# A change to a kernel

A Trainium2 kernel in Tile. Each change is traced through the code before it is run; then its result is given, and at the end why.

## The inputs

From the reference program:

~~~python
D_MODEL = 1024
BATCH = 1
SEQ = 512
DEPTH = 2
GRID_W = 64
CTX_LEN = 256
N_MIXERS = 2
EPS = 1e-6
D_RNN = D_MODEL
RG_BLOCKS = 8
RG_BW = D_RNN // RG_BLOCKS
CONV_W = 4
LRU_C = 8.0
HEAD_DIM = 128
N_HEADS = D_MODEL // HEAD_DIM
N_KV = 2
GROUPS = N_HEADS // N_KV
Q_BLOCK = 128
ROPE_THETA = 10000.0
ROPE_AXIS_DIM = HEAD_DIM // 2
ROPE_NFREQ = ROPE_AXIS_DIM // 2
D_FF = 2816
N_EXPERTS = 8
TOP_K = 2
D_FF_EXPERT = 3584
MOE_BLOCK = 128
N_A = (DEPTH + 1) // 2
N_B = DEPTH // 2
N_DENSE = (DEPTH + 1) // 2
N_MOE = DEPTH // 2
kernel_name = "hybrid_rglru_gqa_moe_diffusion_block"
~~~

The reference program's inputs, by name, type and shape:

~~~text
x: float32 [1, 512, 1024]
c: float32 [1, 1024]
ctx: float32 [1, 256, 1024]
c_ctx: float32 [1024]
ada_w: float32 [2, 1024, 6144]
ada_b: float32 [2, 6144]
norm1_g: float32 [2, 1024]
norm2_g: float32 [2, 1024]
rg_w_in: float32 [1, 1024, 2048]
rg_conv_w: float32 [1, 4, 1024]
rg_conv_b: float32 [1, 1024]
rg_w_a: float32 [1, 2, 8, 128, 128]
rg_b_a: float32 [1, 2, 1024]
rg_w_i: float32 [1, 2, 8, 128, 128]
rg_b_i: float32 [1, 2, 1024]
rg_lam: float32 [1, 2, 1024]
rg_w_out: float32 [1, 1024, 1024]
attn_w_qkv: float32 [1, 1024, 1536]
attn_q_g: float32 [1, 128]
attn_k_g: float32 [1, 128]
attn_w_o: float32 [1, 1024, 1024]
ffn_w1: float32 [1, 1024, 2816]
ffn_w3: float32 [1, 1024, 2816]
ffn_w2: float32 [1, 2816, 1024]
moe_router: float32 [1, 1024, 8]
moe_w1: float32 [1, 8, 1024, 3584]
moe_w3: float32 [1, 8, 1024, 3584]
moe_w2: float32 [1, 8, 3584, 1024]
final_g: float32 [1024]
~~~

## The kernel

This version passes the check below. Parts that the changes do not touch are left out, as marked.

~~~python
from contextlib import ExitStack
import numpy as np
import concourse.bacc as bacc
import concourse.bass as bass
import concourse.tile as tile
from concourse import mybir
from concourse.bass_utils import run_bass_kernel_spmd
F32 = mybir.dt.float32
F32R = mybir.dt.float32r
BF16 = mybir.dt.bfloat16
I32 = mybir.dt.int32
U32 = mybir.dt.uint32
# ... lines 13 to 17 left out
P = 128
D = 1024
# ... lines 20 to 22 left out
T = L + C
# ... lines 24 to 29 left out
CAPS = (192, 160, 160, 144, 128, 128, 128, 128)
# ... lines 31 to 33 left out
def const_tables():
# ... lines 35 to 43 left out
    t[:, C_CAP:C_CAP + 8] = CAPS
# ... lines 45 to 55 left out
for name, n in (("c", 8), ("c_ctx", 8), ("ada_b", 96), ("norm1_g", 16), ("norm2_g", 16), ("rg_conv_w", 32), ("rg_conv_b", 8),
                ("attn_q_g", 1), ("attn_k_g", 1), ("rg_b_a", 16), ("rg_b_i", 16), ("rg_lam", 16)):
    COLS[name] = (sum(n for _, n in COLS.values()), n)
# ... lines 59 to 69 left out
class Net:
    def __init__(self, tc, I, out, ctx, dbg=None):
        self.tc, self.nc, self.I, self.out, self.ctx = tc, tc.nc, I, out, ctx
        self.dbg = dbg or {}
    def pool(self, stack, name, bufs, **kw):
        kw.setdefault("reuse_waits", "tile")
        return stack.enter_context(self.tc.tile_pool(name=name, bufs=bufs, **kw))
# ... lines 77 to 87 left out
    def ptile(self, name="ps"):
        return self.pp.tile([P, 1024], F32, tag="ps", name=name)
# ... lines 90 to 106 left out
    def load(self, src, a, b):
# ... lines 108 to 110 left out
        if isinstance(src, (list, tuple)):
            n = b // len(src)
            for i, s in enumerate(src):
# ... lines 114 to 120 left out
    def mm3(self, ps, terms, segs, first=True, last=True):
        mm = self.nc.tensor.matmul
        n = len(terms)
        for i, (wh, wl, xh, xl) in enumerate(terms):
            for s, e, v in segs:
                mm(ps[:, s:e], wh, xh[v][:, s - v * L:e - v * L], start=(first and i == 0), stop=False)
            for s, e, v in segs:
                mm(ps[:, s:e], wh, xl[v][:, s - v * L:e - v * L], start=False, stop=False)
            for s, e, v in segs:
                mm(ps[:, s:e], wl, xh[v][:, s - v * L:e - v * L], start=False, stop=(last and i == n - 1))
    def stream(self, tag, dt, name):
        return [self.big.tile([P, KT, n], dt, tag=f"{tag}{v}", name=f"{name}{v}") for v, n in enumerate((L, C))]
# ... lines 133 to 135 left out
    def start(self):
        nc, I, ctx = self.nc, self.I, self.ctx
# ... lines 138 to 146 left out
        nc.sync.dma_start(self.prm, I["columns"])
# ... lines 148 to 170 left out
    def tokens(self, pool, t, bufs):
        xi = pool.tile([P, D], F32, tag="xi", name="xi", bufs=bufs)
        self.nc.sync.dma_start(xi, self.I["x"][0, t * P:(t + 1) * P] if t < 4 else self.I["ctx"][0, (t - 4) * P:(t - 3) * P])
        return xi
    def load_z(self, ss, t):
        V, S = self.nc.vector, self.nc.scalar
        x = self.tokens(self.st, t, 3)
        junk = self.st.tile([P, D], F32, tag="junk", name="junk")
        S.activation(junk, x, AF.Square, accum_out=ss[:, t, 0:1])
        S.activation(ss[:, t, 1:2], ss[:, t, 0:1], AF.Sqrt, bias=self.eps, scale=1.0 / D)
        V.reciprocal(ss[:, t, 1:2], ss[:, t, 1:2])
        V.tensor_scalar(x, x, ss[:, t, 1:2], None, op0=ALU.mult)
        self.turn(self.zT, x, t)
    def turn(self, dst, src, t):
        nc = self.nc
        ps = self.ptile("xps")
# ... lines 187 to 192 left out
    def first_norm(self, k):
        V, S = self.nc.vector, self.nc.scalar
        A, B = self.A[0][:, 0], self.mod(0, 0)
        for v in range(2):
            z, hi, lo = self.zT[v][:, k], self.HH[v][:, k], self.HL[v][:, k]
            V.tensor_scalar(z, z, A[:, k, v:v + 1], B[:, k, v:v + 1], op0=ALU.mult, op1=ALU.add)
            S.activation(hi, z, AF.Copy)
            V.tensor_tensor(lo, z, hi.bitcast(F32), op=ALU.subtract)
    def ada(self, l, t, m=4, before=None, tags=None):
        nc = self.nc
        w = self.I["ada_w"][l].rearrange("(k p) n -> p k n", p=P)[:, :, t * P:(t + m) * P]
        n = m * P
        ps = self.sp.tile([P, 512], F32, tag="sm", name="aps")[:, :n]
# ... lines 206 to 221 left out
        sums = self.arow.tile([P, 4, 2], F32, tag="asum", name="asum", bufs=2)[:, :m]
        nc.vector.tensor_reduce(sums, pt.rearrange("p (b k v) -> p b v k", b=m, k=4)[:, :, 0:2], axis=AX.X, op=ALU.add)
        self.columns(l, t, m, sums, 2)
    def columns(self, l, t, m, sums, nv):
# ... lines 226 to 228 left out
        nc.vector.tensor_tensor(dst, sums, bias.unsqueeze(2).to_broadcast((P, m, nv)), op=ALU.add)
        for which, c, name in ((0, 1, "norm1_g"), (1, 4, "norm2_g")):
            if t // 8 == c:
                g = self.cols(name)[:, 8 * l + t % 8:8 * l + t % 8 + m]
                nc.vector.scalar_tensor_tensor(self.A[l][:, which, t % 8:t % 8 + m, 0:nv], dst, 1.0,
                                               g.unsqueeze(2).to_broadcast((P, m, nv)), op0=ALU.add, op1=ALU.mult)
    def ada_v(self, l, chunk, pool):
        nc = self.nc
        V = nc.vector
        w = self.I["ada_w"][l].rearrange("(k p) n -> p k n", p=P)
        nv = 2 if l == 0 or chunk < 4 else 1
        acc = pool.tile([P, 2, 512], F32, tag="aacc", name="aacc", bufs=1)
        for h in range(4):
            raw = pool.tile([P, 2, 512], F32, tag="araw", name="araw", bufs=2)
# ... lines 243 to 252 left out
        ps = self.sp.tile([P, 512], F32, tag="sm", name="aps")
# ... lines 254 to 272 left out
    def spread(self, r, n, pool):
        nc = self.nc
        ps = self.ptile("rs")
        for t in range(n // P):
            nc.tensor.transpose(ps[:, t * P:(t + 1) * P], r[:, t:t + 1].to_broadcast((P, P)), self.ident)
# ... lines 278 to 280 left out
    def norm(self, l, which, seg, pool, out=None, full=None, between=None, tags=None):
# ... lines 282 to 286 left out
        acc = pool.tile([P, n], F32, tag=tacc, name="acc", bufs=2 if tags else 1)
# ... lines 288 to 292 left out
        r = self.inv_rms_cols(acc, n, D, pool)
# ... lines 294 to 314 left out
        V = nc.vector
# ... lines 316 to 320 left out
        V.tensor_tensor(x, x, lam, op=ALU.min)
        V.tensor_scalar(x, x, -87.0, None, op0=ALU.max)
        V.tensor_scalar(n, x, 1.4426950408889634, None, op0=ALU.mult)
# ... lines 324 to 328 left out
        V.tensor_scalar(q, f, c[0], None, op0=ALU.mult)
        for k in c[1:]:
            V.scalar_tensor_tensor(q, q, k, f, op0=ALU.add, op1=ALU.mult)
        V.tensor_scalar(q, q, 1.0, None, op0=ALU.add)
        V.tensor_scalar(n, n, 127.0, 8388608.0, op0=ALU.add, op1=ALU.mult)
        V.tensor_copy(ni, n)
        V.tensor_tensor(y, q, ni.bitcast(F32), op=ALU.mult)
        V.tensor_scalar(q, y, 2.0, None, op0=ALU.add)
        V.reciprocal(q, q)
        V.tensor_tensor(y, y, q, op=ALU.mult)
        V.tensor_tensor(u, y, y, op=ALU.mult)
# ... lines 340 to 342 left out
        V.tensor_scalar(q, q, 1.0, 2.0, op0=ALU.add, op1=ALU.mult)
        V.tensor_tensor(q, q, y, op=ALU.mult)
        V.tensor_scalar(x, lam, -1.0, 0.0, op0=ALU.mult, op1=ALU.max)
        V.tensor_tensor(q, q, x, op=ALU.add)
        self.n4, self.p4, self.hba, self.hbi = t("n4"), t("p4"), t("hba"), t("hbi")
        V.tensor_scalar(self.n4, q, -4.0, None, op0=ALU.mult)
        V.tensor_scalar(self.p4, q, 4.0, None, op0=ALU.mult)
# ... lines 350 to 354 left out
    def fetch_in(self, c):
        win = self.I["rg_w_in"][0].rearrange("(k p) n -> p k n", p=P)
        return self.load([win[:, :, o + c * P:o + (c + 1) * P] for o in (0, D)], 8, 256)
    def rglru(self):
        nc, tc, I = self.nc, self.tc, self.I
        V, S = nc.vector, nc.scalar
        cw, cb = self.cols("rg_conv_w"), self.cols("rg_conv_b")
        SC, PADW = 517, 774
        wo = I["rg_w_out"][0].rearrange("(k p) n -> p k n", p=P)
        us = {}
        def out_part(i, ks, first, last, ps=None, segs=SEGS):
# ... lines 366 to 381 left out
        with ExitStack() as st:
# ... lines 383 to 389 left out
            def fetch(c):
                u = self.fetch_in(c) if c else self.win0
                gw = two.tile([P, 2, 2, P], F32, tag="gw", name="gw", bufs=3)
                for i, n in enumerate(("rg_w_a", "rg_w_i")):
                    nc.sync.dma_start(gw[:, i], I[n][0, :, c].rearrange("d i o -> i d o"))
                return u, gw
            def front(c):
# ... lines 397 to 405 left out
                S.activation(xb[:, 2:2 + L], px[:, 0:L], AF.Copy)
                S.activation(xb[:, SC:SC + C], px[:, L:T], AF.Copy)
                cv = one.tile([P, PADW - 3], F32, tag="cv", name="cv")
                S.activation(cv, xb[:, 0:771], AF.Identity, bias=cb[:, c:c + 1], scale=cw[:, c:c + 1])
# ... lines 410 to 424 left out
                S.activation(gel, pg[:, :T], AF.Gelu_apprx_tanh)
# ... lines 426 to 430 left out
            for c in range(KT):
                if c + 2 < KT:
                    blocks[c + 2] = fetch(c + 2)
                if c + 1 < KT:
                    nxt = front(c + 1)
# ... lines 436 to 438 left out
                for d in range(2):
# ... lines 440 to 442 left out
                    for i, b, dst in ((0, self.hba, th), (1, self.hbi, ti)):
                        pa = self.ptile("pa")
                        for j, (g, x) in enumerate(gw):
                            for s, e, _ in SEGS:
                                nc.tensor.matmul(pa[:, s:e], g[:, i, d], x[:, s:e], start=(j == 0), stop=(j == len(gw) - 1))
                        S.activation(dst, pa[:, :T], AF.Tanh, bias=b[:, dc:dc + 1], scale=0.5)
                    ths.append(th)
                    tis.append(ti)
                if c == KT - 2:
# ... lines 452 to 454 left out
                    for v, n in enumerate(("xt", "ctxt")):
                        for h in (0, 4):
                            nc.sync.dma_start(self.xT[v][:, h:h + 4], I[n].rearrange("(k p) t -> p k t", p=P)[:, h:h + 4])
# ... lines 458 to 468 left out
                for d in range(2):
# ... lines 470 to 474 left out
                    S.activation(a, th, AF.Exp, bias=n4, scale=n4)
                    S.activation(th, th, AF.Tanh, bias=p4, scale=p4)
                    S.activation(a2, a, AF.Square)
# ... lines 478 to 480 left out
                for d in range(2):
                    S.activation(vv[d], vv[d], AF.Sqrt, scale=0.25)
# ... lines 483 to 499 left out
                if c + 1 < KT:
                    xc, gel, gw = nxt
# ... lines 502 to 521 left out
    def open_ffn(self):
# ... lines 523 to 526 left out
        self.u1 = self.load(self.I["ffn_w1"][0].rearrange("(k p) n -> p k n", p=P)[:, :, 0:256], 8, 256)
        self.turns = [self.wst] * 2
    def ffn(self):
        self.cuts = 4
        nc, I = self.nc, self.I
        w1 = I["ffn_w1"][0].rearrange("(k p) n -> p k n", p=P)
        w3 = I["ffn_w3"][0].rearrange("(k p) n -> p k n", p=P)
        w2 = I["ffn_w2"][0].rearrange("(f p) n -> p f n", p=P)
# ... lines 535 to 537 left out
        with self.ffn_stack:
            mod = self.pool(self.ffn_stack, "mod", 2)
            mods = (x for c in range(12) for x in self.ada_v(1, c, mod))
            for ch in range(nch):
# ... lines 542 to 545 left out
                def up(segs, f):
# ... lines 547 to 550 left out
                    sg = hp.tile([P, T], F32, tag="sg", name="sg")
                    nc.scalar.activation(sg[:, a:e], p1[:, a:e], AF.Silu)
                    self.mm3(p3, self.lin_terms(u3, cc), segs)
                    nc.vector.tensor_tensor(sg[:, a:e], p3[:, a:e], sg[:, a:e], op=ALU.mult)
                    self.split(hh[:, f, a:e], hl[:, f, a:e], sg[:, a:e])
                def down(segs):
                    for c in range(KT):
                        cc = slice(c * P, (c + 1) * P)
                        ps = self.ptile("py")
                        self.mm3(ps, [(u2[0][:, f, cc], u2[1][:, f, cc], [hh[:, f, s:e] for s, e, _ in SEGS],
                                       [hl[:, f, s:e] for s, e, _ in SEGS]) for f in range(2)], segs)
# ... lines 562 to 566 left out
                def second():
                    w = self.load(w2[:, 2 * ch:2 * ch + 2, :], 2, 1024)
                    if end:
                        for _ in mods:
                            pass
                    return w
                for segs in ((lat, con) if ch == 0 else (con, lat) if end else (SEGS,)):
# ... lines 574 to 582 left out
                    if end and segs is lat:
                        self.turns, self.wn = [self.wst] * 2, 0
                        wa = I["attn_w_qkv"][0].rearrange("(k p) n -> p k n", p=P)
# ... lines 586 to 589 left out
    def attention(self):
        nc, I = self.nc, self.I
        V, S, mm = nc.vector, nc.scalar, nc.tensor.matmul
        w = I["attn_w_qkv"][0].rearrange("(k p) n -> p k n", p=P)
        LAT = SEGS[:1]
        with ExitStack() as st:
# ... lines 596 to 598 left out
            nc.gpsimd.dma_start(rope, I["rope"])
# ... lines 600 to 608 left out
            def rotary(dst, src, scale=None):
                y = two.tile([P, L], F32, tag="rt", name="rt")
                for a in range(0, P, 32):
                    b = a ^ 32
                    S.activation(y[a:a + 32], src[b:b + 32], AF.Copy, scale=1.0 if scale is None else scale[b:b + 32])
# ... lines 614 to 621 left out
            def value(t):
# ... lines 623 to 625 left out
                for k in range(KT):
# ... lines 627 to 629 left out
                    mm(ps[:, 0:256], xh, uv[0][:, k], start=(k == 0), stop=False)
                    mm(ps[:, 0:256], xl, uv[0][:, k], start=False, stop=False)
                    mm(ps[:, 0:256], xh, uv[1][:, k], start=False, stop=(k == 7))
# ... lines 633 to 637 left out
            def query(h, ps, pn, then=None):
# ... lines 639 to 643 left out
                S.activation(sq, ps[:, 0:L], AF.Square)
                def sums():
                    for t in range(4):
                        mm(pn[:, t:t + 1], sq[:, t * P:(t + 1) * P], self.ones[:, 0:1], start=True, stop=True)
                    V.tensor_copy(ru[:, h], pn[:, 0:4])
                    if then:
                        then()
                later.append(sums)
                rotary(Q[:, h], ps[:, 0:L], qg)
            def root(h, n):
                r = ru[:, h:h + n]
                S.activation(r, r, AF.Sqrt, bias=self.eps, scale=1.0 / P)
# ... lines 656 to 664 left out
            krs = [two.tile([P, T], F32, tag="p", name="kr") for _ in range(2)]
            sqs = Q[:, 4:7].rearrange("p a b -> p (a b)")
            def keys(g, ps, s, e):
                S.activation(sqs[:, g * T + s:g * T + e], ps, AF.Square)
                S.activation(krs[g][:, s:e], ps, AF.Copy, scale=self.cols("attn_k_g"))
            pc = small("pkc")
            for g in range(2):
                for i, (wh, wl, xh, xl) in enumerate(tk[g]):
                    for j, (a, b) in enumerate(((wh, xh), (wh, xl), (wl, xh))):
                        mm(pc[:, g * C:(g + 1) * C], a, b[1], start=(i == j == 0), stop=(i == KT - 1 and j == 2))
# ... lines 675 to 679 left out
            pks = [self.ptile("pk") for _ in range(2)]
# ... lines 681 to 713 left out
            def score(i):
# ... lines 715 to 723 left out
                for s, e, _ in SEGS:
                    mm(ps[:, s:e], QH, KH[:, g, s:e], start=True, stop=False)
                for s, e, _ in SEGS:
                    mm(ps[:, s:e], QH, KL[:, g, s:e], start=False, stop=False)
                for s, e, _ in SEGS:
                    mm(ps[:, s:e], QL, KH[:, g, s:e], start=False, stop=True)
            def soft(i):
# ... lines 731 to 740 left out
                S.activation(p, ps[:, :T], AF.Exp, bias=sc[:, 1:2], scale=r, accum_out=sc[:, 2:3])
                if i % 2 == 0:
                    sums[i // 2] = two.tile([P, 2], F32, tag="sums", name="sums", bufs=3)
# ... lines 744 to 751 left out
            def values(n, half):
# ... lines 753 to 755 left out
                if half == 0:
                    outs[n] = pop.tile([P, 512], F32, tag="po", name="po")
                    for t in range(2):
                        nc.tensor.transpose(outs[n][:, 256 + t * P:256 + (t + 1) * P], sums[n][:, t:t + 1].to_broadcast((P, P)), self.ident)
                po, rr = outs[n][:, 0:256], outs[n][:, 256:512]
                for j in range(3 * half, 3 * half + 3):
                    mm(po, VH[:, j, gs], pTh[:, j], start=(j == 0), stop=False)
                    mm(po, VH[:, j, gs], pTl[:, j], start=False, stop=False)
                    mm(po, VL[:, j, gs], pTh[:, j], start=False, stop=(j == 5))
                if half:
                    us = slice(256 * u, 256 * u + 256)
                    o = two.tile([P, 512], F32, tag="rt", name="ov")
                    S.activation(o[:, 256:512], rr, AF.Copy)
# ... lines 769 to 797 left out
        wo = I["attn_w_o"][0].rearrange("(k p) n -> p k n", p=P)
# ... lines 799 to 808 left out
    def route(self):
        nc, I, tc = self.nc, self.I, self.tc
        V, S, mm = nc.vector, nc.scalar, nc.tensor.matmul
        LAT = SEGS[:1]
        self.dram = dp = self.pool(self.ctx, "dram", 1, space=DRAM)
        self.h2d = dp.tile([L, D], F32, name="h2d")
        self.xd = dp.tile([L + P, D], F32, name="xd")
        self.tabd = dp.tile([NX, 16], F32, name="tabd")
        ct = self.ct
        with ExitStack() as st:
# ... lines 819 to 821 left out
            nc.gpsimd.dma_start(rraw, I["moe_router"][0].rearrange("(k p) e -> p k e", p=P))
# ... lines 823 to 827 left out
            def rows(src, dst, j):
# ... lines 829 to 831 left out
                ht = two.tile([P, D], F32, tag="ht", name="ht", bufs=3)
                S.activation(ht, ps, AF.Copy)
                nc.sync.dma_start(dst[j * P:(j + 1) * P, :], ht)
            def logits(parts, i):
                pl = self.sp.tile([P, 512], F32, tag="sm", name="plog")
                for k in range(KT):
                    for x in parts:
                        mm(pl[0:16, 0:C], rt[:, k], x[:, k], start=(k == 0 and x is parts[0]), stop=(k == KT - 1 and x is parts[1]))
# ... lines 840 to 868 left out
            self.keep = kp = self.pool(self.ctx, "keep", 1, side="right")
            self.dump("lg", lg)
            mx = one.tile([P, 4, 8], F32, name="mx")
            mi = one.tile([P, 4, 8], U32, name="mi")
            for j in range(4):
                V.max(mx[:, j], lg[:, j])
                V.max_index(mi[:, j], mx[:, j], lg[:, j])
            ix = one.tile([P, 4, 2], F32, name="ix")
            V.tensor_copy(ix, mi[:, :, 0:2])
            gate = self.gate = kp.tile([P, 4, 2], F32, name="gate")
            V.tensor_tensor(gate[:, :, 0], mx[:, :, 0], mx[:, :, 1], op=ALU.subtract)
            S.activation(gate[:, :, 1], gate[:, :, 0], AF.Tanh, scale=0.5)
            V.tensor_scalar(gate[:, :, 0], gate[:, :, 1], 0.5, 0.5, op0=ALU.mult, op1=ALU.add)
            V.tensor_scalar(gate[:, :, 1], gate[:, :, 1], -0.5, 0.5, op0=ALU.mult, op1=ALU.add)
            i8 = ct[:, C_I8:C_I8 + 8]
            E = self.E = [kp.tile([P, 4, 8], F32, name=f"E{k}") for k in range(2)]
            for k in range(2):
                V.tensor_tensor(E[k], i8.unsqueeze(1).to_broadcast((P, 4, 8)), ix[:, :, k:k + 1].to_broadcast((P, 4, 8)), op=ALU.is_equal)
            M = one.tile([P, 4, 8], F32, name="M")
            V.tensor_tensor(M, E[0], E[1], op=ALU.add)
            Mb = one.tile([P, 4, 8], BF16, name="Mb")
            V.tensor_copy(Mb, M)
            Mp = one.tile([P, 5, 8], F32, name="Mp")
            V.memset(Mp[:, 0], 0.0)
            for j in range(4):
                V.tensor_tensor(Mp[:, j + 1], Mp[:, j], M[:, j], op=ALU.add)
            Mpb = one.tile([P, 5, 8], BF16, name="Mpb")
            V.tensor_copy(Mpb, Mp)
            Ub = one.tile([P, P], BF16, name="Ub")
            V.tensor_copy(Ub, ct[:, C_U:C_U + P])
            oneb = one.tile([P, P], BF16, name="oneb")
            V.memset(oneb, 1.0)
            pc = self.sp.tile([P, 512], F32, tag="sm", name="pc")
            mm(pc[:, 0:32], Ub, Mb.rearrange("p j e -> p (j e)"), start=True, stop=False)
            mm(pc[:, 0:32], oneb, Mpb[:, 0:4].rearrange("p j e -> p (j e)"), start=False, stop=True)
            mm(pc[:, 32:40], oneb, Mpb[:, 4], start=True, stop=True)
            pos = one.tile([P, 4, 8], F32, name="pos")
            V.tensor_copy(pos, pc[:, 0:32].rearrange("p (j e) -> p j e", j=4))
            cnt = self.cnt = kp.tile([P, 8], F32, name="cnt")
            V.tensor_copy(cnt, pc[:, 32:40])
            key = one.tile([P, 8], F32, name="key")
            V.scalar_tensor_tensor(key, cnt, 8.0, i8, op0=ALU.mult, op1=ALU.subtract)
            w8 = one.tile([P, 8, 8], F32, name="w8")
            sq8 = (P, 8, 8)
            V.tensor_tensor(w8, key.unsqueeze(1).to_broadcast(sq8), key.unsqueeze(2).to_broadcast(sq8), op=ALU.is_gt)
            rank = one.tile([P, 8], F32, name="rank")
            V.tensor_reduce(rank, w8, axis=AX.X, op=ALU.add)
            R = self.R = kp.tile([P, 8, 8], F32, name="R")
            V.tensor_tensor(R, rank.unsqueeze(1).to_broadcast(sq8), i8.unsqueeze(2).to_broadcast(sq8), op=ALU.is_equal)
            eid = self.eid = kp.tile([P, 8], F32, name="eid")
            V.tensor_tensor(w8, R, i8.unsqueeze(1).to_broadcast(sq8), op=ALU.mult)
            V.tensor_reduce(eid, w8, axis=AX.X, op=ALU.add)
            pm = one.tile([P, 4, 8], F32, name="pm")
            V.scalar_tensor_tensor(pm, pos, 1.0, M, op0=ALU.add, op1=ALU.mult)
            big = one.tile([P, 4, 8, 8], F32, name="big")
            self.posr = kp.tile([P, 4, 8], F32, name="posr")
            for j in range(4):
                V.tensor_tensor(big[:, j], R, pm[:, j].unsqueeze(1).to_broadcast(sq8), op=ALU.mult)
            V.tensor_reduce(self.posr, big, axis=AX.X, op=ALU.add)
            self.iota = kp.tile([P, 192], BF16, name="iota")
            V.tensor_copy(self.iota, ct[:, C_IOTA:C_IOTA + 192])
            self.tokid = kp.tile([P, 4, 3], BF16, name="tokid")
            V.tensor_copy(self.tokid, ct[:, C_TOK:C_TOK + 16].rearrange("p (j v) -> p j v", v=4)[:, :, 0:3])
    def rank_gates(self):
        V, kp, E, gate = self.nc.vector, self.keep, self.E, self.gate
        big = kp.tile([P, 4, 8, 8], F32, name="gbig")
        pm = kp.tile([P, 4, 8], F32, name="gpm")
        self.gater = kp.tile([P, 4, 8], F32, name="gater")
        V.tensor_tensor(pm, E[0], gate[:, :, 0:1].to_broadcast((P, 4, 8)), op=ALU.mult)
        V.tensor_tensor(E[1], E[1], gate[:, :, 1:2].to_broadcast((P, 4, 8)), op=ALU.mult)
        V.tensor_tensor(pm, pm, E[1], op=ALU.add)
        for j in range(4):
            V.tensor_tensor(big[:, j], self.R, pm[:, j].unsqueeze(1).to_broadcast((P, 8, 8)), op=ALU.mult)
# ... lines 942 to 955 stand in the diff
        V.tensor_reduce(cntr, w8, axis=AX.X, op=ALU.add)
        V.tensor_tensor(cntr, cntr, ct[:, C_CAP:C_CAP + 8], op=ALU.subtract)
        nb = kp.tile([P, 8], F32, name="nb")
        V.tensor_scalar(nb, cntr, 0.0, None, op0=ALU.is_gt)
        for b in (128.0, 256.0):
            V.scalar_tensor_tensor(nb, cntr, b, nb, op0=ALU.is_gt, op1=ALU.add)
        cum = kp.tile([P, 9], F32, name="cum")
        V.memset(cum[:, 0:1], 0.0)
        for r in range(8):
            V.tensor_tensor(cum[:, r + 1:r + 2], cum[:, r:r + 1], nb[:, r:r + 1], op=ALU.add)
        self.nbi = kp.tile([P, 1], I32, name="nbi")
        V.tensor_copy(self.nbi, cum[:, 8:9])
        shp = (P, NX, 8)
        i16 = ct[:, C_IOTA:C_IOTA + NX]
        ib = i16.unsqueeze(2).to_broadcast(shp)
        V.tensor_tensor(W[0], ib, cum[:, 0:8].unsqueeze(1).to_broadcast(shp), op=ALU.is_gt)
        V.tensor_tensor(W[1], ib, cum[:, 1:9].unsqueeze(1).to_broadcast(shp), op=ALU.is_gt)
        V.tensor_tensor(tab[:, :, 0:8], W[0], W[1], op=ALU.subtract)
        V.tensor_tensor(W[0], ib, cum[:, 0:8].unsqueeze(1).to_broadcast(shp), op=ALU.subtract)
        V.tensor_scalar(W[0], W[0], 1.0, 128.0, op0=ALU.subtract, op1=ALU.mult)
        V.tensor_tensor(W[0], W[0], ct[:, C_CAP:C_CAP + 8].unsqueeze(1).to_broadcast(shp), op=ALU.add)
        V.tensor_tensor(W[0], W[0], tab[:, :, 0:8], op=ALU.mult)
        V.tensor_reduce(tab[:, :, 8], W[0], axis=AX.X, op=ALU.add)
# ... lines 979 to 991 stand in the diff
        out = []
        for h in range(2):
            if bycol:
                r, m = raw[:, :, h * b // 2:(h + 1) * b // 2], a
            else:
                r, m = raw[:, h * a // 2:(h + 1) * a // 2], a // 2
            hi, lo = (self.ms.tile([P, 1024], F32R, tag=t, name=t, bufs=5)[:, :a * b // 2].rearrange("p (a b) -> p a b", a=m)
                      for t in ("hi", "lo"))
            self.split(hi, lo, r)
            out.append((hi, lo))
        return out
    def gather(self, slot, places, n):
        nc = self.nc
        V = nc.vector
        sel = self.mo2.tile([P, 4, 192], BF16, tag="sel", name="sel")
        for j in range(4):
            V.tensor_scalar(sel[:, j, :n], self.iota[:, :n], places[:, j:j + 1], None, op0=ALU.is_equal)
        gxs = []
        ids = self.mo2.tile([P, 2, 2], I32, tag=f"ids{slot}", name="ids")
        idf = self.mo2.tile([P, 2, 8], F32, tag=f"idf{slot}", name="idf")
        for q, (a, m) in enumerate(((0, P), (P, n - P))):
            if m <= 0:
                continue
            ps = self.tr.tile([P, 512], F32, tag="tr", name="pid")
            for j in range(4):
                nc.tensor.matmul(ps[:m, 0:3], sel[:, j, a:a + m], self.tokid[:, j], start=(j == 0), stop=(j == 3))
            f, o = idf[:m, q], ids[:m, q]
            V.tensor_copy(f[:, 0:3], ps[:m, 0:3])
            V.tensor_tensor(f[:, 0:1], f[:, 0:1], f[:, 1:2], op=ALU.add)
            V.tensor_copy(o[:, 0:1], f[:, 0:1])
            gx = self.mo2.tile([P, D], F32, tag="gx", name="gx", bufs=3)
            nc.gpsimd.indirect_dma_start(out=gx[:m], out_offset=None, in_=self.h2d[:, :],
                                         in_offset=bass.IndirectOffsetOnAxis(ap=o[:, 0:1], axis=0))
            c = self.ct[:m, C_EMPTY:C_EMPTY + 2]
            V.tensor_scalar(f[:, 2:3], f[:, 2:3], c[:, 1:2], c[:, 0:1], op0=ALU.mult, op1=ALU.add)
            V.tensor_tensor(o[:, 1:2], f[:, 0:1], f[:, 2:3], op=ALU.add)
            gxs.append((gx, a, m))
        return dict(n=n, slot=slot, sel=sel, ids=ids, idf=idf, gxs=gxs)
    def weights(self, X, e):
        I = self.I
        X["w1"], X["w3"] = (I[n][0][bass.ds(e, 1)].rearrange("o (k p) n -> p (o k) n", p=P) for n in ("moe_w1", "moe_w3"))
        X["w2"] = I["moe_w2"][0][bass.ds(e, 1)].rearrange("o (f p) n -> p (o f) n", p=P)
    def gates(self, X, gates):
        V = self.nc.vector
        val = self.mo2.tile([P, 4, 3], BF16, tag="val", name="val")
        res = self.mo2.tile([P, 2, 4], F32, tag="res", name="res")
        V.tensor_copy(val[:, :, 0], gates)
        V.tensor_tensor(res[:, 0], gates, val[:, :, 0], op=ALU.subtract)
        V.tensor_copy(val[:, :, 1], res[:, 0])
        V.tensor_tensor(res[:, 1], res[:, 0], val[:, :, 1], op=ALU.subtract)
        V.tensor_copy(val[:, :, 2], res[:, 1])
        for q, (gx, a, m) in enumerate(X["gxs"]):
            ps = self.tr.tile([P, 512], F32, tag="tr", name="pgt")
            for j in range(4):
                self.nc.tensor.matmul(ps[:m, 0:3], X["sel"][:, j, a:a + m], val[:, j], start=(j == 0), stop=(j == 3))
            f = X["idf"][:m, q]
            V.tensor_copy(f[:, 3:6], ps[:m, 0:3])
            V.tensor_tensor(f[:, 3:4], f[:, 3:4], f[:, 4:5], op=ALU.add)
            V.tensor_tensor(f[:, 6:7], f[:, 3:4], f[:, 5:6], op=ALU.add)
    def gathered(self, X):
        n = X["n"]
        XG = X["XG"] = self.mo1.tile([P, KT, 2 * n], F32R, tag=f"XG{X['slot']}", name="XG")
        for gx, a, m in X["gxs"]:
            for k0 in (0, 4):
                pt = self.tr.tile([P, 512], F32, tag="tr", name="pgx")
                for k in range(4):
                    self.nc.tensor.transpose(pt[:, k * m:(k + 1) * m], gx[:m, (k0 + k) * P:(k0 + k + 1) * P], self.ident[:m, :m])
                pv = pt[:, :4 * m].rearrange("p (k t) -> p k t", k=4)
                self.split(XG[:, k0:k0 + 4, a:a + m], XG[:, k0:k0 + 4, n + a:n + a + m], pv)
            yield
    def flush(self):
# ... lines 1063 to 1067 left out
    def hidden(self, X):
        X["HT"] = self.mo1.tile([P, FE // P, 2 * P], F32R, tag=f"HT{X['slot']}", name="HT")
        for ch in range(FE // 512):
            yield from self.hidden_512(X, ch)
    def hidden_512(self, X, ch):
        nc = self.nc
        V, S, mm = nc.vector, nc.scalar, nc.tensor.matmul
        xh, xl = X["XG"][:, :, 0:P], X["XG"][:, :, P:2 * P]
        both = self.psum()
        sg = self.mo2.tile([P, 512], F32, tag="sg", name="sg")
        for wi, w in enumerate((X["w1"], X["w3"])):
            ps = both[:, wi]
            for h in range(2):
                for i, (hi, lo) in enumerate(self.unit2(w[:, 4 * h:4 * h + 4, ch * 512:(ch + 1) * 512], 4, 512)):
                    for k in range(2):
                        kk = 4 * h + 2 * i + k
                        mm(ps, xh[:, kk], hi[:, k], start=(kk == 0), stop=False)
                        mm(ps, xl[:, kk], hi[:, k], start=False, stop=False)
                        mm(ps, xh[:, kk], lo[:, k], start=False, stop=(kk == 7))
                    if i == 0:
                        self.flush()
                if h == 1 and wi == 0:
                    S.activation(sg, ps, AF.Silu)
                if h == 1 and wi == 1:
                    V.tensor_tensor(sg, ps, sg, op=ALU.mult)
                    self.pending.append(lambda: self.transposed(X, ch, sg))
                yield
    def transposed(self, X, ch, sg):
        pt = self.tr.tile([P, 512], F32, tag="tr", name="pht")
        for k in range(4):
            self.nc.tensor.transpose(pt[:, k * P:(k + 1) * P], sg[:, k * P:(k + 1) * P], self.ident)
        HT = X["HT"][:, 4 * ch:4 * ch + 4]
        self.split(HT[:, :, 0:P], HT[:, :, P:2 * P], pt.rearrange("p (k t) -> p k t", k=4))
    def turned(self, ps, w, x, n, first, last):
        mm = self.nc.tensor.matmul
        wh, wl = w
        if first:
            mm(ps[:, 0:2 * n], wh, x, start=True, stop=False)
        mm(ps[:, 0:n], wl, x[:, 0:n], start=False, stop=False)
        if not first:
            mm(ps[:, 0:2 * n], wh, x, start=False, stop=last)
    def both(self, ps, n, tag):
        t = self.mo2.tile([P, 2, 192], F32, tag=tag, name=tag)[:, :, :n]
        self.nc.scalar.activation(t, ps[:, :, n:2 * n], AF.Copy)
        self.nc.vector.tensor_tensor(t, ps[:, :, 0:n], t, op=ALU.add)
        return t
    def hidden_t(self, X):
        n = X["n"]
        X["HT"] = self.mo1.tile([P, FE // P, 2 * CAPS[0]], F32R, tag=f"HT{X['slot']}", name="HT")[:, :, 0:2 * n]
        for u in range(FE // 256):
            ts = []
            for wi, w in enumerate((X["w1"], X["w3"])):
                ps = self.psum()
                for h, (hi, lo) in enumerate(self.unit2(w[:, :, u * 256:(u + 1) * 256], KT, 256, True)):
                    for k in range(KT):
                        self.turned(ps[:, h], (hi[:, k], lo[:, k]), X["XG"][:, k], n, k == 0, k == KT - 1)
                    if h == 1:
                        self.flush()
                ts.append(self.both(ps, n, f"t{wi}"))
                if wi == 0:
                    self.nc.scalar.activation(ts[0], ts[0], AF.Silu)
                else:
                    self.nc.vector.tensor_tensor(ts[1], ts[0], ts[1], op=ALU.mult)
                    HT = X["HT"][:, 2 * u:2 * u + 2]
                    self.split(HT[:, :, 0:n], HT[:, :, n:2 * n], ts[1])
                yield
    def scatter(self, X, yt, q, m):
        self.nc.gpsimd.indirect_dma_start(out=self.xd[:, :], in_=yt[:m], in_offset=None, compute_op=ALU.add,
                                          out_offset=bass.IndirectOffsetOnAxis(ap=X["ids"][:m, q, 1:2], axis=0))
    def outputs(self, X):
        V, mm = self.nc.vector, self.nc.tensor.matmul
        nf = FE // P
        ys = self.psum()
        for u in range(nf // 2):
            for i, (hi, lo) in enumerate(self.unit2(X["w2"][:, 2 * u:2 * u + 2, :], 2, 1024)):
                f = 2 * u + i
                th, tl = X["HT"][:, f, 0:P], X["HT"][:, f, P:2 * P]
                for n in range(2):
                    ns = slice(512 * n, 512 * n + 512)
                    mm(ys[:, n], th, hi[:, 0, ns], start=(f == 0), stop=False)
                    mm(ys[:, n], tl, hi[:, 0, ns], start=False, stop=False)
                    mm(ys[:, n], th, lo[:, 0, ns], start=False, stop=(f == nf - 1))
                if i == 0:
                    self.flush()
            if f < nf - 1:
                yield
        yt = self.mo1.tile([P, D], F32, tag="yt", name="yt")
        for n in range(2):
            ns = slice(512 * n, 512 * n + 512)
            V.scalar_tensor_tensor(yt[:, ns], ys[:, n], X["idf"][:, 0, 6:7], self.g2b[:, ns], op0=ALU.mult, op1=ALU.mult)
        self.scatter(X, yt, 0, P)
    def outputs_t(self, X):
        n = X["n"]
        yt = [self.mo2.tile([P, D], F32, tag="gx", name="yt", bufs=3) for _ in range(2)]
        for c in range(4):
            ys = self.psum()
            for r in range(4):
                for h, (hi, lo) in enumerate(self.unit2(X["w2"][:, 7 * r:7 * r + 7, c * 256:(c + 1) * 256], 7, 256, True)):
                    for f in range(7):
                        self.turned(ys[:, h], (hi[:, f], lo[:, f]), X["HT"][:, 7 * r + f], n, r == 0 and f == 0, r == 3 and f == 6)
                    if h == 1:
                        self.flush()
                if r == 3:
                    t = self.both(ys, n, "t0")
                    self.pending.append(lambda: self.transposed_y(X, c, t, yt))
                yield
    def transposed_y(self, X, c, t, yt):
        pt = self.tr.tile([P, 512], F32, tag="tr", name="pyt")
        cs = slice(c * 256, c * 256 + 256)
        for q, (a, m) in enumerate(((0, P), (P, X["n"] - P))):
            for h in range(2):
                self.nc.tensor.transpose(pt[:m, (2 * q + h) * P:(2 * q + h + 1) * P], t[:, h, a:a + m], self.ident)
            self.nc.vector.scalar_tensor_tensor(yt[q][:m, cs], pt[:m, 256 * q:256 * q + 256], X["idf"][:m, q, 6:7],
# ... lines 1181 to 1204 stand in the diff
        nc, tc, I = self.nc, self.tc, self.I
        V, S = nc.vector, nc.scalar
        self.pending = []
        with ExitStack() as st:
            self.mo2 = self.pool(st, "mo2", 2)
            self.mo1 = self.pool(st, "mo1", 1)
            self.ms = self.pool(st, "ms", 4)
            self.hb = self.pool(st, "hb", 3, space=PSUM)
            self.tr = self.pool(st, "tr", 2, space=PSUM)
# ... lines 1214 to 1220 stand in the diff
                for X, r in zip(Xs, ranks):
                    self.weights(X, nc.sync.value_load(eidi[0:1, r:r + 1], min_val=0, max_val=NE - 1))
                if between:
                    between()
                for X, r in zip(Xs, ranks):
# ... lines 1226 to 1237 stand in the diff
                nc.sync.dma_start(tb, self.tabd[bass.ds(it, 1), :].to_broadcast((P, 16)))
                ti = self.mo1.tile([1, 1], I32, tag="tbi", name="tbi")
                V.tensor_copy(ti, tb[0:1, 9:10])
                e = nc.sync.value_load(ti[0:1, 0:1], min_val=0, max_val=NE - 1)
                w = self.mo1.tile([P, 4, 8], F32, tag="tw", name="tw")
                pl = self.mo1.tile([P, 2, 4], F32, tag="tp", name="tp")
                for i, src in enumerate((self.posr, self.gater)):
                    V.tensor_tensor(w, src, tb[:, 0:8].unsqueeze(1).to_broadcast((P, 4, 8)), op=ALU.mult)
                    V.tensor_reduce(pl[:, i], w, axis=AX.X, op=ALU.add)
                V.tensor_scalar(pl[:, 0], pl[:, 0], tb[:, 8:9], None, op0=ALU.subtract)
                X = self.gather("b", pl[:, 0], P)
                self.weights(X, e)
                self.gates(X, pl[:, 1])
                self.weave([self.gathered(X)])
                self.experts([X])
            self.final()
# ... lines 1254 to 1260 stand in the diff
            ss = self.mo2.tile([P, 2], F32, tag="ss", name="ss")
            o = self.ms.tile([P, D], F32, tag="lo", name="o", bufs=5)
            if j == 0:
                V.scalar_tensor_tensor(o, x, 1.0, x, op0=ALU.mult, op1=ALU.mult, accum_out=ss[:, 0:1])
            else:
                S.activation(o, x, AF.Square, accum_out=ss[:, 0:1])
            S.activation(ss[:, 1:2], ss[:, 0:1], AF.Sqrt, bias=self.eps, scale=1.0 / D)
            V.reciprocal(ss[:, 1:2], ss[:, 1:2])
            V.scalar_tensor_tensor(o, x, ss[:, 1:2], fg, op0=ALU.mult, op1=ALU.mult)
            nc.sync.dma_start(self.out[0, j * P:(j + 1) * P, :], o)
    def run(self, upto=9):
        self.cuts = 2
        nc = self.nc
        self.fillers = []
        self.start()
        self.nrm_stack = ExitStack()
        self.HH, self.HL = [None, None], [None, None]
        with ExitStack() as st:
            self.st = self.pool(st, "first", 1)
            self.zT = [self.st.tile([P, KT, n], F32, tag=f"zT{v}", name="zT") for v, n in enumerate((L, C))]
            ss = self.st.tile([P, 6, 2], F32, name="ss")
            w, w1 = self.wst, self.pool(st, "wst1", 1)
            self.turns = [w, w, w1, "h", "x", w, w, w1, w]
            self.zs = [self.ptile(n) for n in ("px", "pg")]
            self.ada(0, 0, 2, lambda: nc.sync.dma_start(self.ct, self.I["consts"]))
            self.load_z(ss, 0)
            self.load_z(ss, 1)
            self.load_z(ss, 2)
            self.load_z(ss, 3)
            self.load_z(ss, 4)
            self.load_z(ss, 5)
            self.win0 = self.fetch_in(0)
            self.ada(0, 8, 2)
            self.new_h(0)
            self.new_h(1)
            terms = [self.lin_terms(self.win0, slice(i * P, i * P + P)) for i in range(2)]
            for k in range(KT):
                if k % 2 == 0 and k + 2 < KT:
                    for t in (0, 8):
                        self.ada(0, t + k + 2, 2)
                self.first_norm(k)
                for ps, t in zip(self.zs, terms):
                    self.mm3(ps, t[k:k + 1], SEGS, k == 0, k == KT - 1)
        self.dump("acol0", self.acol[0][:, 0:16])
        if upto < 1: return
        self.fillers = [(0, 4 * c) for c in range(4, 9)]
        self.rglru()
        if upto < 2: return
        self.ffn()
        if upto < 3: return
        self.attention()
        if upto < 4: return
        self.route()
        self.big_stack.close()
        self.ps_stack.close()
        self.moe()
    def close(self):
        self.nrm_stack.close()
        self.wst_stack.close()
        self.big_stack.close()
        self.ps_stack.close()
def kernel(**inputs):
    nc = bacc.Bacc("TRN2", target_bir_lowering=False, num_devices=1)
    arrays = layout(inputs)
    I = {}
    feed = {}
    for k, a in arrays.items():
        t = nc.dram_tensor(f"in_{k}_dram", a.shape, mybir.dt.from_np(a.dtype), kind="ExternalInput")
        I[k] = t.ap()
        feed[f"in_{k}_dram"] = a
    out = nc.dram_tensor("out_0_dram", (1, L, D), F32, kind="ExternalOutput")
    with tile.TileContext(nc) as tc, ExitStack() as ctx:
        Net(tc, I, out.ap(), ctx).run()
    r = run_bass_kernel_spmd(nc, [feed], core_ids=[0])
    return r.results[0]["out_0_dram"]
~~~

## The check

Each version is built for the chip and then run in the instruction-level simulator with its race detector on. The run must end, and the outputs must be finite and agree with the reference within bounds. A version can fail by a data race, a semaphore race, a deadlock, NaN or inf, wrong values, a read of memory that it has not written, or a refusal by the build. The simulator fills memory that was never written with NaN and refuses most reads of bytes that still belong to an earlier tile. Tile gives a tile its slot at its first write; tiles of one tag take their slots in the order in which the code first writes them, while other ready work may be reordered; a deadlock over slots is found when the kernel is built.

## Change 1, to the kernel above

~~~diff
--- before.py
+++ after.py
@@ -942,14 +942,13 @@
         V.tensor_reduce(self.gater, big, axis=AX.X, op=ALU.add)
     def late_tables(self):
         nc, kp, ct = self.nc, self.keep, self.ct
-        V, S, mm = nc.vector, nc.scalar, nc.tensor.matmul
+        V = nc.vector
         sq8 = (P, 8, 8)
-        room = self.mo1.tile([P, D], F32, tag="yt", name="room")
+        room = self.mo2.tile([P, D], F32, tag="gx", name="room", bufs=3)
         nc.gpsimd.memset(room, 0.0)
         zero, tab = room[:, 0:P], room[:, P:P + NX * 16].rearrange("p (n c) -> p n c", c=16)
         W = [room[:, 384 + i * P:512 + i * P].rearrange("p (n r) -> p n r", r=8) for i in range(2)]
         w8 = room[:, 640:704].rearrange("p (a b) -> p a b", b=8)
-        dgs = [room[:, 704 + i * P:832 + i * P] for i in range(2)]
         nc.gpsimd.dma_start(self.xd[L:L + P, :].rearrange("p (a b) -> p a b", b=P), zero.unsqueeze(1).to_broadcast((P, KT, P)))
         cntr = kp.tile([P, 8], F32, name="cntr")
         V.tensor_tensor(w8, self.R, self.cnt.unsqueeze(1).to_broadcast(sq8), op=ALU.mult)
@@ -979,13 +978,21 @@
         V.tensor_tensor(W[0], self.eid.unsqueeze(1).to_broadcast(shp), tab[:, :, 0:8], op=ALU.mult)
         V.tensor_reduce(tab[:, :, 9], W[0], axis=AX.X, op=ALU.add)
         nc.gpsimd.dma_start(self.tabd.rearrange("(o n) c -> o n c", o=1), tab[0:1])
-        self.g2b = kp.tile([P, D], F32, name="g2b")
+    def g2_rows(self):
+        V, S, mm = self.nc.vector, self.nc.scalar, self.nc.tensor.matmul
+        dgs = self.mo2.tile([P, 512], F32, tag="sg", name="dgs").rearrange("p (a b) -> p a b", a=4)
+        self.g2b = self.keep.tile([P, D], F32, name="g2b")
         ps = self.psum().rearrange("p a b -> p (a b)")
         for k in range(KT):
-            dg = dgs[k % 2]
+            dg = dgs[:, k % 4]
             V.tensor_scalar(dg, self.ident, self.mod(1, 5)[:, k, 0:1], None, op0=ALU.mult)
             mm(ps[:, k * P:(k + 1) * P], self.ones, dg, start=True, stop=True)
         S.activation(self.g2b, ps, AF.Copy)
+    def warm(self, X, n):
+        ps = self.tr.tile([P, 512], F32, tag="tr", name="warm")
+        s = X["sel"]
+        for _ in range(n):
+            self.nc.tensor.matmul(ps.rearrange("p (j n) -> p j n", j=4), s[:, 0, 0:P], s[:, :, 0:P], start=True, stop=True)
     def unit2(self, src, a, b, bycol=False):
         raw = self.ms.tile([P, 2048], F32, tag="raw", name="raw", bufs=4)[:, :a * b].rearrange("p (a b) -> p a b", a=a)
         self.nc.sync.dma_start(raw, src)
@@ -1181,24 +1188,24 @@
                                                 self.g2b[:m, cs], op0=ALU.mult, op1=ALU.mult)
             if c == 3:
                 self.scatter(X, yt[q], q, m)
-    def weave(self, gens, at=None, do=None):
+    def weave(self, gens, do={}):
         i = 0
         while gens:
             gens = [g for g in gens if next(g, self) is not self]
             i += 1
-            if i == at:
-                r = do()
+            if do.get(i):
+                r = do[i]()
                 if r is not None:
                     gens.append(r)
-    def experts(self, Xs, then=None):
+    def experts(self, Xs, then=None, early=None):
         nxt = []
         gens = [(self.hidden_t if X["n"] > P else self.hidden)(X) for X in Xs[::-1]]
-        self.weave(gens, 20, lambda: nxt.extend(then() if then else []))
+        self.weave(gens, {6: early, 20: lambda: nxt.extend(then() if then else [])})
         def turn():
             for X in nxt:
                 yield from self.gathered(X)
         gens = [(self.outputs_t if X["n"] > P else self.outputs)(X) for X in Xs[::-1]]
-        self.weave(gens, 2, turn)
+        self.weave(gens, {2: turn})
         self.flush()
         return nxt
     def moe(self):
@@ -1214,7 +1221,7 @@
             eidi = self.keep.tile([1, 8], I32, name="eidi")
             def pair(i, between=None):
                 ranks = (i, i + 4)
-                Xs = [self.gather("ab"[k], self.posr[:, :, r], CAPS[r]) for k, r in enumerate(ranks)]
+                Xs = [self.gather("ab"[k], self.posr[:, :, ranks[k]], CAPS[ranks[k]]) for k in (1, 0)][::-1]
                 if i == 0:
                     last = Xs[1]["idf"][0:1, 0, 0:1]
                     V.scalar_tensor_tensor(eidi, last.to_broadcast((1, 8)), 0.0, self.eid[0:1], op0=ALU.mult, op1=ALU.add)
@@ -1226,12 +1233,13 @@
                     self.gates(X, self.gater[:, :, r])
                 return Xs
             Xs = pair(0, self.rank_gates)
-            self.late_tables()
-            self.weave([self.gathered(X) for X in Xs])
-            self.fg = self.mo1.tile([P, D], F32, name="fg")
-            nc.gpsimd.dma_start(self.fg, I["final_g"].unsqueeze(0).to_broadcast((P, D)))
+            for X in Xs[::-1]:
+                for _ in self.gathered(X):
+                    pass
+            self.g2_rows()
+            self.warm(Xs[1], 24)
             for i in range(4):
-                Xs = self.experts(Xs, (lambda: pair(i + 1)) if i < 3 else None)
+                Xs = self.experts(Xs, (lambda: pair(i + 1)) if i < 3 else None, self.late_tables if i == 0 else None)
             n = nc.values_load(self.nbi[0:1, 0:1], min_val=0, max_val=NX)
             with tc.For_i(0, n, 1) as it:
                 tb = self.mo1.tile([P, 16], F32, tag="tb", name="tb")
@@ -1254,7 +1262,8 @@
     def final(self):
         nc = self.nc
         V, S = nc.vector, nc.scalar
-        fg = self.fg
+        fg = self.mo1.tile([P, D], F32, tag="XGa", name="fg")
+        nc.gpsimd.dma_start(fg, self.I["final_g"].unsqueeze(0).to_broadcast((P, D)))
         for j in range(4):
             x = self.ms.tile([P, D], F32, tag="hi", name="x", bufs=5)
             nc.sync.dma_start(x, self.xd[j * P:(j + 1) * P, :])
~~~

### Trace

1. The hunks in order.
- `late_tables` head: `room` moves from `mo1` tag `yt` to `mo2` tag `gx` (`bufs=3`, [128, 1024] fp32); `dgs` leaves `room`.
- `g2_rows` is split off: `dgs` on `mo2` tag `sg` as [128, 4, 128], `g2b` in `keep`, one `psum()` tile. `warm` is new: one `tr` PSUM tile, matmuls on `X["sel"]`.
- `weave` takes a dict of round to callback; `experts` gains `early` at round 6.
- `pair` gathers slot b before slot a, then reverses the list.
- `moe`: `gathered` runs b then a, then `g2_rows`, `warm(Xs[1], 24)`; `late_tables` becomes `early` for i = 0; the `fg` load leaves.
- `final`: `fg` on `mo1` tag `XGa`, loaded there.

2. Shapes per pair. Ranks (i, i+4) give slot a n = 192, 160, 160, 144 and slot b n = 128 always. Slot a makes two `gx` tiles (m = 128 and n-128 = 64, 32, 32, 16); slot b makes one, as `if m <= 0: continue` skips q = 1. After `[::-1]`, `Xs[0]` is a with rank i and `Xs[1]` is b, so `zip(Xs, ranks)` still matches. `last = Xs[1]["idf"][0:1, 0, 0:1]` is b's column 0, written in `gather`.

3. Is `weave` equivalent? `do.get(6)` is None when `early` is None and is skipped. `late_tables` returns None, and so does `nxt.extend`. `turn` returns a generator that is appended, as before. `hidden_t` yields 14 × 2 = 28 times and `hidden` 7 × 4 = 28 times, so rounds 6 and 20 are both reached.

4. Do the `gx` slots suffice? Pair 0 fills three: b0, a0, a1. All are read by the transposes in `gathered` before `experts`. At round 6 `room` takes a free slot. Its last accesses are the vector table ops and two gpsimd DMAs reading it; none needs a later `gx` tile. At round 20 pair 1 writes b0, a0, a1; the third may need the slot of `room`, which is released by work traced 14 rounds earlier.

In the output phase `yt = [self.mo2.tile(... tag="gx" ...) for _ in range(2)]` are first written in `transposed_y` for c = 0. That is queued at r == 3 (round 4) and flushed in round 5. `turn` joins after round 2 and yields in rounds 3, 4, 5: a0, a1, b0. In round 5 `turn` is last in the list, so `yt[0]` and `yt[1]` are written before b0 is read; they take the slots of a0 and a1, already consumed. Three tiles live: b0, `yt[0]`, `yt[1]`. The order of first writes is b0, a0, a1, `yt[0]`, `yt[1]`, so no earlier tile waits on a later one. If slots went strictly in turn, `yt[0]` would wait for b0's release. b0's transposes need `tr` slots: `pyt` holds one of two while its reader waits, and the two `pgx` tiles for k0 = 0, 4 come after `pyt` in the tag and can pass through the other slot. They write `XGb`, whose former tile was released with the hidden phase. Slots come from a free pool, and neither reading closes a cycle.

5. Does `warm` read written bytes? `s[:, :, 0:P]` is [128, 4, 128] of b's `sel`, written as `sel[:, j, :n]` with n = 128 for j = 0..3; a's tile is not used. Operands are bf16 in SBUF, K = 128, M = 128, 512 fp32 output columns: exactly one bank, the limit that the Trainium skill page "PSUM — Partial Sum Buffer" sets. Each matmul has `start=True, stop=True`, values are 0/1 counts, and nothing reads the result. The 24 matmuls rewrite one bank from full-array tiles; the same page states that matmuls start and complete in program order. The three-dimensional output view merges to a contiguous 512 columns.

6. `sel` lifetime: the tag has 2 slots, b's and a's. `warm` extends b's to just before `experts`. The next `sel` is written at round 20, later than both releases.

7. `g2_rows`. `dgs[:, k % 4]` for k = 0..7: slots 0, 1, 2, 3, 0, 1, 2, 3; each is written whole by `tensor_scalar` before its matmul, and the rewrite at k = 4 follows the read at k = 0 under Tile's tracking of one tile. Outputs `ps[:, k*128:(k+1)*128]` cover 1024 columns over two banks, each a closed group, so the bit clearing of `start` loses no sum. `g2b` is first read in `outputs` and `transposed_y`, traced afterwards. `dgs` is the first `sg` tile and is released before `hidden` needs its second.

8. Does the later `late_tables` come before its readers? It writes `xd[L:L+P]` zeros, `tabd`, `nbi`. The first `scatter` is in the output phase of i = 0, after the whole hidden phase, so it is traced after the zero fill on the same `xd` tile. `nbi` and `tabd` are read after the four pairs. Its inputs `R`, `cnt`, `eid`, `ct` are in `keep` or older; `rank_gates` rewrites only `E[1]`, which is not read here. `tab` columns 10..15 come from `memset(room, 0.0)`. It uses no PSUM now, so the three `hb` slots are not pressed mid-weave: `hidden` holds one, `hidden_t` one at a time.

9. `fg` under `XGa`. The tag's size is the largest tile: 8 × 384 × 4 = 12288 bytes per partition against 4096 for `fg`, so no growth. The last `XGa` tile belongs to pair 3 and is released after its hidden phase; the `For_i` body uses slot "b" only. `fg` is written by a same-dtype fp32 broadcast DMA, source repeating over partitions, before its read in `scalar_tensor_tensor(o, x, ss[:, 1:2], fg, ...)`. The tag mixes F32R and F32 tiles, but each tile writes its own bytes before reading. The removed load took only its own 4096-byte tile with it.

10. Pool stack: `keep` tiles `cntr`, `nb`, `cum`, `nbi` are merely created later; totals shrink or stay equal.

11. Weighing. No read precedes its write, and no slot cycle forms in steps 4, 6, 7 and 9. The riskiest new accesses are `warm`'s read of `sel`, closed by `sel[:, j, :n]` with n = 128 for `Xs[1]`, and the fourth user of the three `gx` slots, closed by `room` being released before round 20 and by a0 and a1 being consumed before `yt` is written. Residual risk lies in the slot scheduling of `gx` and `tr`. The version should pass.

Verdict before the run: it passes the check (chance of passing: 77 in 100).

### Result

The version passed the check.

## Why change 1 passed

A near version read memory that it had not written, or went out of bounds:

~~~text
RuntimeError: Attempt to read data for sbuf tensor sel_10118 (id: 820) accessed memory that's potentially conflicting with
  - cs_87 (line 162, 
~~~

From that version to this one:

~~~diff
--- before.py
+++ after.py
@@ -991,7 +991,7 @@
     def warm(self, X, n):
         ps = self.tr.tile([P, 512], F32, tag="tr", name="warm")
-        s = X["sel"].rearrange("p j n -> p (j n)")
+        s = X["sel"]
         for _ in range(n):
-            self.nc.tensor.matmul(ps, s[:, 0:P], s[:, 0:512], start=True, stop=True)
+            self.nc.tensor.matmul(ps.rearrange("p (j n) -> p j n", j=4), s[:, 0, 0:P], s[:, :, 0:P], start=True, stop=True)
     def unit2(self, src, a, b, bycol=False):
         raw = self.ms.tile([P, 2048], F32, tag="raw", name="raw", bufs=4)[:, :a * b].rearrange("p (a b) -> p a b", a=a)
~~~

The most fragile place is the moving operand of the new `warm` matmuls. The rule comes from the check and the message: for most reads, those of these matmuls among them, every byte read must have been written under this tile. `sel` is allocated as `[P, 4, 192]`, but `gather` writes only `sel[:, j, :n]`, and `warm(Xs[1], 24)` passes slot b, where n = 128. Columns 128..191 of each j stay unwritten. The passing line reads `s[:, :, 0:P]`, four runs of 128 columns with a step of 192, exactly the written set; the stationary operand `s[:, 0, 0:P]` lies inside it.

The near version flattened the tile with `rearrange("p j n -> p (j n)")` and read `s[:, 0:512]`. Flat columns 0..511 cover j = 0 whole, j = 1 whole and j = 2 columns 0..127, so flat 128..191 and 320..383, 128 columns in all, were never written under `sel`. The message names a read of `sel_10118` conflicting with `cs_87`, likely an earlier tile at those addresses, in lines left out.

The other reads of `sel`, in `gather` and `gates`, use `a:a + m`, which ends at n. Nothing reads the `warm` output, so on a chip the stale read would likely be harmless (not run).

The trace in hindsight. The forecast was right. Step 5 decided it: `s[:, :, 0:P]` lies inside `sel[:, j, :n]` for n = 128. It never noted the 192-column allocation that makes this a risk.

Step 8's "`hidden` holds one" fits `hidden_512`, which calls `self.psum()` once for each `ch`. Step 4's "14 rounds earlier" also holds, as 20 − 6 = 14. Step 8's count rests on `psum()`, which is left out, as do step 7's two banks; step 4's flush timing rests on the left-out `flush`. The pass settles the slot doubts on `gx` and `tr` for this build.

To carry over. When a new instruction reads a tile that is allocated wider than it is filled (here 192 columns, 128 written), map the read's columns, especially after a flattening `rearrange`, onto the written ranges, even when the result is never used.
